# A change to a kernel

A Trainium2 kernel in Tile for eight cores. Each change is traced through the code before it is run; then its result is given, and at the end why.

## The inputs

From the reference program:

~~~python
D_MODEL = 1024
BATCH = 1
SEQ = 2048
DEPTH = 1
D_MIX = D_MODEL
A_HEADS = 4
A_HEAD_DIM = 128
A_WIDTH = A_HEADS * A_HEAD_DIM
CONV_K = 4
CHUNK = 64
B_Q_HEADS = 8
B_KV_HEADS = 2
B_HEAD_DIM = 64
B_GROUP = B_Q_HEADS // B_KV_HEADS
B_WIDTH = B_Q_HEADS * B_HEAD_DIM
B_KV_WIDTH = B_KV_HEADS * B_HEAD_DIM
WINDOW = 128
BLOCK = 128
IN_SIZES = (A_WIDTH, A_WIDTH, A_WIDTH, A_WIDTH, A_HEADS, A_HEADS,
            B_WIDTH, B_KV_WIDTH, B_KV_WIDTH, B_WIDTH)
IN_COLS = sum(IN_SIZES)
DEEPNORM_ALPHA = (2 * DEPTH) ** 0.25
DEEPNORM_BETA = (8 * DEPTH) ** -0.25
LN_EPS = 1e-5
RMS_EPS = 1e-6
L2_EPS = 1e-6
kernel_name = "hybrid_deltanet_swa_sink_alibi_deepnorm"
_drawn_inputs = setup_float32
def setup_float32(seed: int = 0) -> dict:
    key = jax.random.key(0)
    ks = jax.random.split(key, 10)
    x = jax.random.normal(ks[0], (BATCH, SEQ, D_MODEL), jnp.float32)
    col_scale = np.concatenate([
        np.ones(2 * A_WIDTH), np.full(A_WIDTH, DEEPNORM_BETA), np.ones(A_WIDTH + 2 * A_HEADS),
        np.ones(B_WIDTH + B_KV_WIDTH), np.full(B_KV_WIDTH, DEEPNORM_BETA), np.ones(B_WIDTH)]).astype(np.float32)
    w_in = jax.random.normal(ks[1], (DEPTH, D_MODEL, IN_COLS), jnp.float32) * (D_MODEL ** -0.5) * jnp.asarray(col_scale)
    conv_w = jax.random.normal(ks[2], (DEPTH, CONV_K, 3 * A_WIDTH), jnp.float32) * (CONV_K ** -0.5)
    a_log = jnp.log(jax.random.uniform(ks[3], (DEPTH, A_HEADS), jnp.float32, 1.0, 16.0))
    dt = jnp.exp(jax.random.uniform(ks[4], (DEPTH, A_HEADS), jnp.float32, math.log(1e-3), math.log(1e-1)))
    dt_bias = dt + jnp.log(-jnp.expm1(-dt))
    norm_w = 1.0 + 0.02 * jax.random.normal(ks[5], (DEPTH, A_HEAD_DIM), jnp.float32)
    sinks = 0.5 * jax.random.normal(ks[6], (DEPTH, B_Q_HEADS), jnp.float32)
    w_out = jax.random.normal(ks[7], (DEPTH, D_MIX, D_MODEL), jnp.float32) * (D_MIX ** -0.5) * DEEPNORM_BETA
    ln_g = 1.0 + 0.02 * jax.random.normal(ks[8], (DEPTH, D_MODEL), jnp.float32)
    ln_b = 0.02 * jax.random.normal(ks[9], (DEPTH, D_MODEL), jnp.float32)
    return {"x": x, "w_in": w_in, "conv_w": conv_w, "a_log": a_log, "dt_bias": dt_bias,
            "norm_w": norm_w, "sinks": sinks, "w_out": w_out, "ln_g": ln_g, "ln_b": ln_b}
def setup_float32(seed=0):
    import zlib
    import numpy as np
    out = dict(_drawn_inputs(seed))
    spreads = {}
    factors = {'norm_w': 23.83, 'sinks': 36.698, 'ln_g': 8.98, 'ln_b': 8.558}
    for name, (base, spread) in spreads.items():
        noise = np.random.default_rng([zlib.crc32(name.encode()), seed]).standard_normal(out[name].shape)
        drawn = base * np.exp(spread * noise) if base else spread * noise
        out[name] = __import__('jax').numpy.asarray(drawn.astype(out[name].dtype))
    for name, factor in factors.items():
        out[name] = (out[name] * factor).astype(out[name].dtype)
    return out
def setup_inputs():
    return {k: jnp.asarray(v).astype(jnp.bfloat16) for k, v in setup_float32(0).items()}
~~~

## The kernel

This version passes the check below.

~~~python
import contextlib
import numpy as np
import ml_dtypes
import concourse.bass as bass
import concourse.tile as tile
from concourse import mybir
from concourse.libnrt import PhysicalAddress
from concourse.replica_groups import get_dma_mask_from_physical, logical_to_physical_core_id
BF = mybir.dt.bfloat16
F32 = mybir.dt.float32
ACT = mybir.ActivationFunctionType
ALU = mybir.AluOpType
AX = mybir.AxisListType
PS = bass.MemoryType.PSUM
ALPHA = 2.0 ** 0.25
C_Q, C_K, C_V, C_ZA, C_B, C_QB, C_KB, C_VB, C_ZB, C_END = 0, 512, 1024, 1536, 2048, 2056, 2568, 2696, 2824, 3336
def input_shard_spec():
    return {}
def _tables():
    bf = ml_dtypes.bfloat16
    i = np.arange(128)
    lev = np.zeros((128, 5, 32), np.float32)
    s, c = (i % 32)[:, None], np.arange(32)[None, :]
    for n in range(5):
        b = 1 << n
        lev[:, n] = (s // (2 * b) == c // (2 * b)) & ((s // b) % 2 == 0) & ((c // b) % 2 == 1)
    q, k = i[:, None], i[None, :]
    big = -2.0 ** 30
    prev = np.where(k > q, -(q + 128.0 - k), big)
    cur = np.where(k <= q, -(q - k + 0.0), big)
    none = np.full((128, 128), big)
    dist = np.concatenate([np.concatenate([none, cur], 1), np.concatenate([prev, cur], 1)])
    return dict(lev=lev.astype(bf), dist=dist.astype(bf),
                flag=np.concatenate([np.zeros((128, 1)), np.ones((128, 1))]).astype(np.float32))
def kernel(tc, ins, outs):
    nc = tc.nc
    dram = {k: nc.inline_tensor(np.ascontiguousarray(v), name="tbl_" + k) for k, v in _tables().items()}
    x, w_in, conv_w = ins["x"], ins["w_in"], ins["conv_w"]
    out = outs[0]
    pid = nc.partition_id()
    PE, DVE, AC, PL, SP = nc.tensor, nc.vector, nc.scalar, nc.gpsimd, nc.sync
    with contextlib.ExitStack() as st:
        cst = st.enter_context(tc.tile_pool(name="cst", bufs=1))
        wk = st.enter_context(tc.tile_pool(name="wk", bufs=2))
        ps = st.enter_context(tc.tile_pool(name="ps", bufs=2, space=PS))
        pj = st.enter_context(tc.tile_pool(name="pj", bufs=4, space=PS))
        def P(tag, shape, name, dt=F32):
            if tag == "pj":
                return pj.tile(shape, dt, tag=tag, name=name)
            return ps.tile(shape, dt, tag=tag, name=name)
        def C(shape, name, dt=BF):
            return cst.tile(shape, dt, name=name)
        wo = C([128, 8, 1024], "wo")
        big = C([128, 4096], "big")
        w_sb = C([128, 8, C_END], "w_sb")
        wv = w_in[0].rearrange("(k p) c -> p k c", p=128)
        def wload(c0, c1):
            SP.dma_start(w_sb[:, :, c0:c1], wv[:, :, c0:c1])
        AC.dma_start(w_sb[:, 0:4, C_K:C_K + 256], wv[:, 0:4, C_K:C_K + 256])
        cw = C([48, 128], "cw")
        AC.dma_start(cw[:], conv_w[0].rearrange("j (t p) -> (j t) p", p=128))
        AC.preload_act_table_set("natural_log_exp_and_others")
        x_nat = C([128, 3, 1024], "x_nat")
        xr = x[0]
        for b in range(2):
            SP.dma_start(x_nat[:, 1 + b, :], xr[bass.ds(pid * 256 + 128 * b, 128), :])
        flag = C([128, 1], "flag", F32)
        SP.dma_start(flag[:], dram["flag"][bass.ds((pid > 0) * 128, 128), :])
        start = nc.s_assert_within((pid > 0) * (pid * 256 - 128), 0, 1664)
        SP.dma_start(x_nat[:, 0, :], xr[bass.ds(start, 128), :])
        SP.dma_start(w_sb[:, 4:8, C_K:C_K + 256], wv[:, 4:8, C_K:C_K + 256])
        w_ab = C([128, 8, 8], "w_ab")
        SP.dma_start(w_ab[:], wv[:, :, C_B:C_B + 8])
        def bcast(src, n, name, eng):
            t = C([128, n], name)
            eng.dma_start(t[:], src.partition_broadcast(128))
            return t
        alog = bcast(ins["a_log"][0], 4, "alog", AC)
        dtb = bcast(ins["dt_bias"][0], 4, "dtb", AC)
        sinks = bcast(ins["sinks"][0], 8, "sinks", AC)
        nw = C([128, 1], "nw")
        AC.dma_start(nw[:], ins["norm_w"][0].rearrange("(p o) -> p o", o=1))
        wload(C_K + 256, C_V)
        lev = C([128, 5, 32], "lev")
        SP.dma_start(lev[:], dram["lev"][:])
        dist = C([128, 2, 256], "dist")
        SP.dma_start(dist[:, 1], dram["dist"][128:256, :])
        SP.dma_start(dist[:, 0], dram["dist"][bass.ds((pid > 0) * 128, 128), :])
        for c0 in (C_V, C_V + 256):
            wload(c0, c0 + 256)
        wload(C_KB, C_ZB)
        wload(C_Q, C_Q + 512)
        wload(C_QB, C_KB)
        wload(C_ZB, C_END)
        wload(C_ZA, C_B)
        wov = ins["w_out"][0].rearrange("(t p) d -> p t d", p=128)
        SP.dma_start(wo[:, 4:8], wov[:, 4:8])
        lng = bcast(ins["ln_g"][0], 1024, "lng", SP)
        lnb = bcast(ins["ln_b"][0], 1024, "lnb", SP)
        st.enter_context(tc.manual_schedule(engines={mybir.EngineType.PE, mybir.EngineType.Activation}))
        zerob = C([128, 512], "zerob")
        PL.memset(zerob[:], 0.0)
        onesb = C([128, 128], "onesb")
        DVE.memset(onesb[:], 1.0)
        identb = C([128, 128], "identb")
        PL.affine_select(identb[:], onesb[:], [[1, 128]], ALU.is_equal, 0.0, base=0, channel_multiplier=-1)
        utri = C([128, 128], "utri")
        PL.affine_select(utri[:], onesb[:], [[1, 128]], ALU.is_ge, 0.0, base=0, channel_multiplier=-1)
        maskn = C([128, 128], "maskn", F32)
        PL.memset(maskn[:], 0.0)
        PL.affine_select(maskn[:], maskn[:], [[1, 128]], ALU.is_ge, -1e30, base=0, channel_multiplier=-1)
        meanb = C([128, 128], "meanb")
        DVE.memset(meanb[:], 1.0 / 128)
        eps = C([128, 3], "eps", F32)
        for j, v in enumerate((1e-6, 1e-5, 5.12e-10)):
            DVE.memset(eps[:, j:j + 1], v)
        Um = C([128, 8, 128], "Um")
        PL.memset(Um[:], 0.0)
        T64 = C([128, 8, 64], "T64")
        PL.memset(T64[:], 0.0)
        Ic = C([128, 32], "Ic")
        for q in range(4):
            qs = slice(32 * q, 32 * q + 32)
            PL.tensor_copy(Ic[qs], identb[qs, qs])
        vbb = C([128, 3, 2, 65], "vbb")
        PL.memset(vbb[:], 1.0)
        swap = C([128, 128], "swap")
        PL.tensor_copy(swap[:, 0:64], identb[:, 64:128])
        PL.tensor_copy(swap[:, 64:128], identb[:, 0:64])
        a_hi = float(np.float32(ml_dtypes.bfloat16(ALPHA)))
        aI = C([128, 2, 128], "aI")
        PL.tensor_scalar(aI[:, 0], identb[:], a_hi, None, ALU.mult)
        PL.tensor_scalar(aI[:, 1], identb[:], ALPHA - a_hi, None, ALU.mult)
        pwarm = P("pj", [128, 512], "pwarm")
        def warm(n):
            for _ in range(n):
                PE.matmul(pwarm[:], zerob[:, 0:128], zerob[:], start=True, stop=True)
        warm(7)
        pw = P("pj", [128, 48], "pw", BF)
        cwf = C([128, 48], "cwf", F32)
        diag_kv = wo[:, 0:4].rearrange("p t d -> p (t d)").rearrange("p (t j m) -> p t j m", t=8, j=4)
        diag_q = C([128, 4, 4, 128], "diag_q")
        def diag(t):
            return diag_q[:, t] if t < 4 else diag_kv[:, t - 4]
        def pool_diag(ts):
            for t in ts:
                for j in range(4):
                    PL.tensor_scalar(diag(t)[:, j], identb[:], cwf[:, 12 * j + t:12 * j + t + 1], None, ALU.mult)
        xT = C([128, 8, 384], "xT")
        for b in (1, 2, 0):
            for hf in range(2):
                pt = P(("dn", "po")[hf], [128, 4, 128], "pxt", BF)
                for k in range(4):
                    if k == 0 and b == 1:
                        warm(1)
                    PE.transpose(pt[:, k], x_nat[:, b, 512 * hf + 128 * k:512 * hf + 128 * k + 128], identb[:])
                if b == 1 and hf == 1:
                    PE.transpose(pw[:], cw[:], identb[0:48, 0:48])
                    DVE.tensor_copy(cwf[:], pw[:])
                dst = xT[:, 4 * hf:4 * hf + 4, 128 * b:128 * b + 128]
                if b == 0:
                    if hf:
                        DVE.tensor_scalar(dst, pt[:], flag[:, 0:1], None, ALU.mult)
                    else:
                        AC.activation(dst, pt[:], ACT.Copy, scale=flag[:, 0:1])
                elif hf:
                    DVE.tensor_copy(dst, pt[:])
                else:
                    AC.copy(dst, pt[:])
        for j in range(4):
            DVE.tensor_scalar(diag(4)[:, j], identb[:], cwf[:, 12 * j + 4:12 * j + 5], None, ALU.mult)
        pool_diag((8, 9, 10, 11))
        bias = C([128, 2, 2, 2, 2, 256], "bias")
        for b in range(2):
            for h in range(8):
                PL.tensor_scalar(bias[:, b, h // 4, h % 2, (h // 2) % 2], dist[:, b], 2.0 ** (-(h + 1)), None, ALU.mult)
        pool_diag((0, 1, 2, 3))
        nsink = C([128, 8], "nsink", F32)
        nwf = C([128, 1], "nwf", F32)
        qkvT = C([128, 12, 256], "qkvT")
        sq = C([128, 4, 256], "sq")
        pend = []
        def finish(t, acc):
            e = wk.tile([128, 256], F32, name="ez")
            AC.activation(e[:], acc, ACT.Tanh, scale=0.5)
            DVE.scalar_tensor_tensor(qkvT[:, t], e[:], 1.0, acc, ALU.add, ALU.mult)
            if 4 <= t < 8:
                DVE.tensor_tensor(sq[:, t - 4], qkvT[:, t], qkvT[:, t], ALU.mult)
        def conv(t, hT):
            pc = P("pj", [128, 256], "pc")
            for j in range(4):
                PE.matmul(pc[:], diag(t)[:, j], hT[:, j:j + 256], start=j == 0, stop=j == 3)
            finish(t, pc[:])
        def flush():
            while pend:
                conv(*pend.pop(0))
        def proj(t):
            ph = P("pj", [128, 259], "ph")
            for k in range(8):
                PE.matmul(ph[:], w_sb[:, k, 128 * t:128 * t + 128], xT[:, k, 125:384], start=k == 0, stop=k == 7)
            flush()
            hT = wk.tile([128, 260], BF, name="hT")
            (AC.copy if t in (1, 3, 4, 7) or t >= 8 else DVE.tensor_copy)(hT[:, 0:259], ph[:])
            pend.append((t, hT))
        kb = C([128, 384], "kb")
        kw = C([128, 384], "kw")
        qb = C([128, 4, 256], "qb")
        gz = C([128, 8, 256], "gz")
        def f_kb():
            pk = P("pj", [128, 384], "pkb")
            for k in range(8):
                PE.matmul(pk[:], w_sb[:, k, C_KB:C_VB], xT[:, k, :], start=k == 0, stop=k == 7)
            flush()
            DVE.tensor_copy(kb[:], pk[:])
        def f_vb():
            pv = P("pj", [128, 3, 128], "pvb")
            for b in range(3):
                for k in range(8):
                    PE.matmul(pv[:, b], xT[:, k, 128 * b:128 * b + 128], w_sb[:, k, C_VB:C_ZB], start=k == 0, stop=k == 7)
            DVE.tensor_scalar(vbb[:, :, :, 0:64], pv[:].rearrange("p b (k d) -> p b k d", k=2), 0.5, None, ALU.mult)
            pk = P("pj", [128, 384], "pkw")
            PE.matmul(pk[:], swap[:], kb[:], start=True, stop=True)
            AC.copy(kw[:], pk[:])
        def f_qb(i):
            pq = P("pj", [128, 256], "pqb")
            for k in range(8):
                PE.matmul(pq[:], w_sb[:, k, C_QB + 128 * i:C_QB + 128 * i + 128], xT[:, k, 128:384], start=k == 0, stop=k == 7)
            flush()
            AC.activation(qb[:, i], pq[:], ACT.Copy, scale=0.125)
        def f_z(t):
            pz = P("pj", [128, 256], "pzg")
            for k in range(8):
                c0 = C_ZA + 128 * t if t < 4 else C_ZB + 128 * (t - 4)
                PE.matmul(pz[:], w_sb[:, k, c0:c0 + 128], xT[:, k, 128:384], start=k == 0, stop=k == 7)
            flush()
            ez = wk.tile([128, 256], F32, name="ez")
            AC.activation(ez[:], pz[:], ACT.Tanh, scale=0.5)
            DVE.scalar_tensor_tensor(gz[:, t], ez[:], 1.0, pz[:], ALU.add, ALU.mult)
            if t < 4:
                PL.tensor_scalar(gz[:, t], gz[:, t], nwf[:, 0:1], None, ALU.mult)
        yT = C([128, 8, 256], "yT")
        swa = {}
        ytok = C([128, 2, 512], "ytok")
        later = []
        def D(key=None):
            for e in [e for e in later if key in (None, e[0])]:
                later.remove(e)
                e[1]()
        def f_s(b, kv):
            D()
            swa[b, kv] = [wk.tile([128, 4, 256], BF, name="Pn"), wk.tile([128, 4], F32, name="nm"), None]
            Pn, nm, _ = swa[b, kv]
            ss = [P("pj", [128, 2, 256], "s") for _ in range(2)]
            for g in range(2):
                PE.matmul(ss[g][:], identb[:], bias[:, b, kv, g], start=True, stop=False)
            for i2 in range(2):
                for g in range(2):
                    ks = kb if g == kv else kw
                    PE.matmul(ss[g][:, i2], qb[64 * g:64 * g + 64, 2 * kv + i2, 128 * b:128 * b + 128], ks[64 * g:64 * g + 64, 128 * b:128 * b + 256], start=False, stop=i2 == 1)
            for g in range(2):
                j = 2 * g
                mx = wk.tile([128, 2], F32, name="mx")
                DVE.tensor_reduce(mx[:], ss[g][:], AX.X, ALU.max)
                DVE.scalar_tensor_tensor(nm[:, j:j + 2], mx[:], -1.0, nsink[:, 4 * kv + j:4 * kv + j + 2], ALU.mult, ALU.min)
                for i2 in range(2):
                    later.append(((b, kv), lambda g=g, j=j, i2=i2: AC.activation(Pn[:, j + i2], ss[g][:, i2], ACT.Exp, bias=nm[:, j + i2:j + i2 + 1])))
        def f_t(b, kv):
            D((b, kv))
            Pn, nm, _ = swa[b, kv]
            pp = P("po" if b == 0 else "pj", [128, 2, 4, 128], "pp", BF)
            for kbk in range(2):
                for j in range(4):
                    PE.transpose(pp[:, kbk, j], Pn[:, j, 128 * kbk:128 * kbk + 128], identb[:])
            PT = wk.tile([128, 2, 4, 128], BF, name="PT")
            AC.copy(PT[:], pp[:])
            swa[b, kv][2] = PT
            DVE.tensor_tensor(nm[:], nm[:], nsink[:, 4 * kv:4 * kv + 4], ALU.subtract)
            AC.activation(nm[:], nm[:], ACT.Exp)
        def f_v(b, kv):
            Pn, nm, PT = swa[b, kv]
            pO = P("po" if b == 0 else "pj", [128, 4, 65], "pO")
            for j in range(4):
                for kbk in range(2):
                    PE.matmul(pO[:, j], PT[:, kbk, j], vbb[:, b + kbk, kv], start=kbk == 0, stop=kbk == 1)
            den = wk.tile([128, 4], F32, name="den")
            DVE.tensor_tensor(den[:], pO[:, :, 64], nm[:], ALU.add)
            DVE.reciprocal(den[:], den[:])
            DVE.tensor_tensor(ytok[:, b, 256 * kv:256 * kv + 256].rearrange("p (i g d) -> p g i d", i=2, g=2), pO[:, :, 0:64].rearrange("p (g i) d -> p g i d", g=2), den[:].rearrange("p (g i) -> p g i", g=2).unsqueeze(3).to_broadcast([128, 2, 2, 64]), ALU.mult)
        def f_y(b):
            py = P("po" if b == 0 else "dn", [128, 4, 128], "pyt", BF)
            for i in range(4):
                PE.transpose(py[:, i], ytok[:, b, 128 * i:128 * i + 128], identb[:])
            def fin_y():
                DVE.tensor_tensor(yT[:, 4:8, 128 * b:128 * b + 128], py[:], gz[:, 4:8, 128 * b:128 * b + 128], ALU.mult)
            if b:
                return fin_y
            fin_y()
        pys = {}
        def f_out(b, n, t):
            if t == 4:
                pys[b, n] = P("pj", [128, 512], "pyo")
            if t < 6:
                PE.matmul(pys[b, n][:], aI[:, t - 4], x_nat[:, 1 + b, 512 * n:512 * n + 512], start=t == 4, stop=False)
            else:
                t -= 2
                PE.matmul(pys[b, n][:], yT[:, t, 128 * b:128 * b + 128], wo[:, t, 512 * n:512 * n + 512], start=False, stop=False)
        def S(b, kv):
            return 1.1, lambda: f_s(b, kv)
        def Z(i):
            return 1.05, lambda: f_z(i)
        T = lambda b, kv: (0.55, lambda: f_t(b, kv))
        V = lambda b, kv: (0.3, lambda: f_v(b, kv))
        Q = lambda t: (1.5, lambda: proj(t))
        fills = [Q(t) for t in (8, 9, 10, 11)]
        fills += [(1.6, f_kb), (1.6, f_vb)]
        fills += [(1.05, lambda i=i: f_qb(i)) for i in range(4)]
        fills += [S(0, 0), Z(4), Z(5), Z(6), T(0, 0), S(0, 1), Z(7), V(0, 0), Q(0), T(0, 1), S(1, 0), Q(1), V(0, 1), Q(2), S(1, 1), T(1, 0), (0.3, lambda: f_y(0)), V(1, 0), Q(3), Z(0)]
        def F(t=1.0):
            while fills and t > 0:
                c, fn = fills.pop(0)
                fn()
                t -= c
        proj(4)
        pab = P("dn", [128, 2, 8], "pab")
        for c in range(2):
            for k in range(8):
                PE.matmul(pab[:, c], xT[:, k, 128 + 128 * c:256 + 128 * c], w_ab[:, k], start=k == 0, stop=k == 7)
        tt = C([128, 2, 8], "tt", F32)
        DVE.tensor_scalar(tt[:, :, 0:4], pab[:, :, 0:4], -1.0, None, ALU.mult)
        DVE.tensor_tensor(tt[:, :, 4:8], pab[:, :, 4:8], dtb[:].unsqueeze(1).to_broadcast([128, 2, 4]), ALU.add)
        pw2 = P("pj", [128, 48], "pw2", BF)
        PE.transpose(pw2[:], cw[:], identb[0:48, 0:48])
        cwf2 = C([128, 48], "cwf2", F32)
        DVE.tensor_copy(cwf2[:], pw2[:])
        def late_diag(t):
            for j in range(4):
                DVE.tensor_scalar(diag(t)[:, j], identb[:], cwf2[:, 12 * j + t:12 * j + t + 1], None, ALU.mult)
        late_diag(5)
        ab = C([128, 2, 8], "ab", F32)
        AC.activation(ab[:], tt[:], ACT.Abs)
        AC.activation(ab[:], ab[:], ACT.Exp, scale=-1.0)
        AC.activation(ab[:], ab[:], ACT.Ln, bias=1.0)
        sp = C([128, 2, 8], "sp", F32)
        DVE.scalar_tensor_tensor(sp[:], tt[:], 0.0, ab[:], ALU.max, ALU.add)
        ea = C([128, 4], "ea", F32)
        AC.activation(ea[:], alog[:], ACT.Exp)
        gg = C([128, 2, 4], "gg", F32)
        DVE.scalar_tensor_tensor(gg[:], sp[:, :, 4:8], -1.0, ea[:].unsqueeze(1).to_broadcast([128, 2, 4]), ALU.mult, ALU.mult)
        g3 = C([128, 2, 8], "g3")
        gr = C([128, 8], "gr", F32)
        ggf = gg[:].rearrange("p c h -> p (c h)")
        DVE.tensor_copy(g3[:, 0], ggf)
        DVE.tensor_tensor(gr[:], ggf, g3[:, 0], ALU.subtract)
        DVE.tensor_copy(g3[:, 1], gr[:])
        late_diag(6)
        proj(5)
        late_diag(7)
        proj(6)
        pG = P("dn", [128, 2, 8], "pG")
        for j in range(2):
            PE.matmul(pG[:, 0], utri[:], g3[:, j], start=j == 0, stop=j == 1)
        for j in range(2):
            PE.matmul(pG[:, 1], onesb[:], g3[:, j], start=j == 0, stop=j == 1)
        G = C([128, 2, 8], "G", F32)
        DVE.tensor_copy(G[:], pG[:])
        beta = C([128, 8], "beta", F32)
        AC.activation(beta[:].rearrange("p (c h) -> p c h", c=2), sp[:, :, 0:4], ACT.Exp, scale=-1.0)
        eGl = C([128, 8], "eGl", F32)
        DVE.tensor_tensor(eGl[:], G[:, 1], G[:, 0], ALU.subtract)
        AC.activation(eGl[:], eGl[:], ACT.Exp)
        neG = C([128, 8], "neG", F32)
        AC.activation(neG[:], G[:, 0], ACT.Exp)
        DVE.tensor_scalar(neG[:], neG[:], -1.0, None, ALU.mult)
        gt = C([128, 8], "gt", F32)
        AC.activation(gt[:], G[:, 1], ACT.Exp)
        AC.activation(nsink[:].rearrange("p (k g i) -> p k g i", k=2, g=2), sinks[:].rearrange("p (k i g) -> p k g i", k=2, i=2), ACT.Copy, scale=-1.0)
        AC.activation(nwf[:], nw[:], ACT.Copy, scale=0.5)
        gI = C([128, 8, 128], "gI")
        for u in range(8):
            PL.tensor_scalar(gI[:, u], identb[:], gt[:, u:u + 1], None, ALU.mult)
        Gm = big[:, 0:2048].bitcast(F32).rearrange("p (u t) -> p u t", u=8)
        qf = C([128, 8, 128], "qf")
        for hf in range(2):
            pb = P("po", [128, 4, 128], "pb")
            for i in range(4):
                for j in range(2):
                    PE.matmul(pb[:, i], g3[:, j, 4 * hf + i:4 * hf + i + 1].to_broadcast([128, 128]), utri[:], start=j == 0, stop=j == 1)
            us = slice(4 * hf, 4 * hf + 4)
            AC.activation(qf[:, us], pb[:], ACT.Exp)
            for i in range(4):
                u = 4 * hf + i
                DVE.scalar_tensor_tensor(Gm[:, u], pb[:, i], G[:, 0, u:u + 1], maskn[:], ALU.subtract, ALU.add)
        AT = big[:, 2048:3072].rearrange("p (u t) -> p u t", u=8)
        E = big[:, 3072:4096].rearrange("p (u t) -> p u t", u=8)
        proj(7)
        F(0.1)
        for hf in range(2):
            AC.activation(E[:, 4 * hf:4 * hf + 4], Gm[:, 4 * hf:4 * hf + 4], ACT.Exp)
        F(0.1)
        pss = P("dn", [128, 8], "pss")
        for h in range(4):
            for c in range(2):
                PE.matmul(pss[:, 4 * c + h:4 * c + h + 1], sq[:, h, 128 * c:128 * c + 128], onesb[:, 0:1], start=True, stop=True)
        f = C([128, 8], "f", F32)
        DVE.tensor_scalar(f[:], pss[:], 4e-6, None, ALU.add)
        ss = C([128, 8], "ss", F32)
        DVE.tensor_copy(ss[:], pss[:])
        DVE.reciprocal(f[:], f[:])
        DVE.tensor_tensor(f[:], f[:], beta[:], ALU.mult)
        kds = C([128, 8], "kds", F32)
        DVE.tensor_tensor(kds[:], f[:], eGl[:], ALU.mult)
        for hf in range(2):
            pk = P("po", [128, 4, 128], "pk")
            for h in range(4):
                kk = qkvT[:, 4 + h, 128 * hf:128 * hf + 128]
                PE.matmul(pk[:, h], kk, kk, start=True, stop=True)
            for h in range(4):
                u = 4 * hf + h
                if hf == 0:
                    DVE.scalar_tensor_tensor(AT[:, u], pk[:, h], f[:, u:u + 1], E[:, u], ALU.mult, ALU.mult)
                else:
                    AC.activation(AT[:, u], pk[:, h], ACT.Copy, scale=f[:, u:u + 1])
            if hf:
                DVE.tensor_tensor(AT[:, 4:8], AT[:, 4:8], E[:, 4:8], ALU.mult)
        ATd = C([128, 8, 32], "ATd")
        for q in range(4):
            qs = slice(32 * q, 32 * q + 32)
            DVE.tensor_copy(ATd[qs], AT[qs, :, qs])
        L = C([128, 5, 8, 32], "L")
        def mask(n):
            DVE.tensor_tensor(L[:, n], ATd[:], lev[:, n].unsqueeze(1).to_broadcast([128, 8, 32]), ALU.mult)
        mask(0)
        Uc = C([128, 8, 32], "Uc")
        Tc = C([128, 8, 32], "Tc")
        DVE.tensor_tensor(Uc[:], Ic[:].unsqueeze(1).to_broadcast([128, 8, 32]), L[:, 0], ALU.subtract)
        for n in range(1, 5):
            mask(n)
        F(4.0)
        def tiles(fn):
            for u in range(8):
                for q in range(4):
                    fn(u, slice(32 * q, 32 * q + 32))
        pT = P("dn", [128, 8, 32], "pT")
        tiles(lambda u, qs: PE.matmul(pT[qs, u], Uc[qs, u], Ic[qs], start=True, stop=True))
        AC.copy(Tc[:], pT[:])
        kd = C([128, 8, 128], "kd")
        R = C([128, 8, 256], "R")
        def kside(hf):
            pkt = P("po", [128, 4, 128], "pkt", BF)
            us = slice(4 * hf, 4 * hf + 4)
            for h in range(4):
                PE.transpose(pkt[:, h], qkvT[:, 4 + h, 128 * hf:128 * hf + 128], identb[:])
            for h in range(4):
                u = 4 * hf + h
                AC.activation(R[:, u, 128:256], pkt[:, h], ACT.Copy, scale=neG[:, u:u + 1])
            DVE.tensor_tensor(kd[:, us], pkt[:], kds[:, us].unsqueeze(2).to_broadcast([128, 4, 128]), ALU.mult)
        def vside(hf):
            pvt = P("po", [128, 4, 128], "pvt", BF)
            us = slice(4 * hf, 4 * hf + 4)
            for h in range(4):
                PE.transpose(pvt[:, h], qkvT[:, 8 + h, 128 * hf:128 * hf + 128], identb[:])
            DVE.tensor_tensor(R[:, us, 0:128], pvt[:], kn[:, us].unsqueeze(2).to_broadcast([128, 4, 128]), ALU.mult)
        QK = C([128, 8, 128], "QK")
        qdT = C([128, 8, 128], "qdT")
        def qside(hf):
            pq = P("po", [128, 4, 128], "pq")
            us = slice(4 * hf, 4 * hf + 4)
            for h in range(4):
                PE.matmul(pq[:, h], qkvT[:, 4 + h, 128 * hf:128 * hf + 128], qkvT[:, h, 128 * hf:128 * hf + 128], start=True, stop=True)
            DVE.tensor_tensor(QK[:, us], pq[:], E[:, us], ALU.mult)
            PL.tensor_tensor(qdT[:, us], qkvT[:, 0:4, 128 * hf:128 * hf + 128], qf[:, us], ALU.mult)
        kn = C([128, 8], "kn", F32)
        I32 = mybir.dt.int32
        hs = C([128, 8], "hs", F32)
        yr = C([128, 8], "yr", F32)
        ti = C([128, 8], "ti", F32)
        DVE.tensor_scalar(hs[:], ss[:], 0.25, 1e-6, ALU.mult, ALU.add)
        DVE.tensor_scalar(ti[:].bitcast(I32), hs[:].bitcast(I32), 1, None, ALU.arith_shift_right)
        DVE.tensor_scalar(yr[:].bitcast(I32), ti[:].bitcast(I32), -1, 0x5f3759df, ALU.mult, ALU.add)
        for _ in range(3):
            DVE.tensor_tensor(ti[:], yr[:], yr[:], ALU.mult)
            DVE.tensor_tensor(ti[:], ti[:], hs[:], ALU.mult)
            DVE.tensor_scalar(ti[:], ti[:], -0.5, 1.5, ALU.mult, ALU.add)
            DVE.tensor_tensor(yr[:], yr[:], ti[:], ALU.mult)
        DVE.tensor_tensor(kn[:], yr[:], hs[:], ALU.mult)
        Y = C([128, 8, 32], "Y")
        for n in range(1, 5):
            F(1.1)
            pY = P("dn", [128, 8, 32], "pY")
            tiles(lambda u, qs: PE.matmul(pY[qs, u], L[qs, n, u], Tc[qs, u], start=True, stop=True))
            AC.copy(Y[:], pY[:])
            D()
            F(1.1 if n != 2 else 1.2)
            D()
            if n == 2:
                kside(0)
                kside(1)
            pZ = P("dn", [128, 8, 32], "pZ")
            pZt = P("dn", [128, 8, 32], "pZt")
            tiles(lambda u, qs: PE.matmul(pZ[qs, u], Uc[qs, u], Y[qs, u], start=True, stop=True))
            tiles(lambda u, qs: PE.matmul(pZt[qs, u], Y[qs, u], Uc[qs, u], start=True, stop=True))
            DVE.tensor_tensor(Tc[:], Tc[:], pZ[:], ALU.subtract)
            DVE.tensor_tensor(Uc[:], Uc[:], pZt[:], ALU.subtract)
            if n == 4:
                for q in range(4):
                    qs = slice(32 * q, 32 * q + 32)
                    DVE.tensor_copy(Um[qs, :, qs], Uc[qs])
                DVE.tensor_copy(T64[0:32, :, 0:32], Tc[0:32])
                DVE.tensor_copy(T64[32:64, :, 32:64], Tc[32:64])
            if n == 3:
                vside(0)
            if n == 4:
                vside(1)
        F(1.1)
        pY = P("dn", [128, 8, 32], "pY5")
        for u in range(8):
            for q in (0, 2):
                a, b = slice(32 * q, 32 * q + 32), slice(32 * q + 32, 32 * q + 64)
                PE.matmul(pY[b, u], AT[a, u, b], Tc[a, u], start=True, stop=True)
        for q in (1, 3):
            qs = slice(32 * q, 32 * q + 32)
            AC.activation(Y[qs], pY[qs], ACT.Copy, scale=-1.0)
        D()
        F(1.1)
        pZ = P("dn", [128, 8, 32], "pZ5")
        pZt = P("dn", [128, 8, 32], "pZt5")
        for u in range(8):
            PE.matmul(pZ[32:64, u], Uc[32:64, u], Y[32:64, u], start=True, stop=True)
        for u in range(8):
            for q in (0, 2):
                a, b = slice(32 * q, 32 * q + 32), slice(32 * q + 32, 32 * q + 64)
                PE.matmul(pZt[a, u], Y[b, u], Uc[b, u], start=True, stop=True)
        DVE.tensor_copy(T64[32:64, :, 0:32], pZ[32:64])
        for q in (0, 2):
            a = slice(32 * q, 32 * q + 32)
            AC.copy(Um[a, :, 32 * q + 32:32 * q + 64], pZt[a])
        F(1.1)
        Y6 = C([128, 8, 64], "Y6")
        pY = P("dn", [128, 8, 64], "pY6")
        for u in range(8):
            PE.matmul(pY[64:128, u], AT[0:64, u, 64:128], T64[0:64, u], start=True, stop=True)
        AC.activation(Y6[64:128], pY[64:128], ACT.Copy, scale=-1.0)
        F(1.1)
        pZt = P("dn", [128, 8, 64], "pZt6")
        for u in range(8):
            PE.matmul(pZt[0:64, u], Y6[64:128, u], Um[64:128, u, 64:128], start=True, stop=True)
        AC.copy(Um[0:64, :, 64:128], pZt[0:64])
        F(0.8)
        SP.dma_start(wo[:, 0:4], wov[:, 0:4])
        for u in range(8):
            PL.tensor_scalar(E[:, u], E[:, u], f[:, u:u + 1], None, ALU.mult)
        uw = C([128, 8, 256], "uw")
        for i in range(4):
            pu = P(("dn", "po")[i % 2], [128, 2, 256], "pu")
            for j in range(2):
                PE.matmul(pu[:, j], Um[:, 2 * i + j], R[:, 2 * i + j], start=True, stop=True)
            if i % 2:
                DVE.tensor_copy(uw[:, 2 * i:2 * i + 2], pu[:])
            else:
                AC.copy(uw[:, 2 * i:2 * i + 2], pu[:])
        B1 = C([128, 4, 128], "B1")
        A1 = C([128, 4, 128], "A1")
        A2T = C([128, 4, 128], "A2T")
        pA = P("dn", [128, 4, 128], "pA")
        for h in range(4):
            PE.matmul(pA[:, h], kd[:, h], uw[:, h, 128:256], start=True, stop=False)
            PE.matmul(pA[:, h], identb[:], gI[:, h], start=False, stop=True)
        AC.copy(A1[:], pA[:])
        pA2 = P("dn", [128, 4, 128], "pA2")
        for h in range(4):
            PE.matmul(pA2[:, h], uw[:, 4 + h, 128:256], kd[:, 4 + h], start=True, stop=False)
            PE.matmul(pA2[:, h], identb[:], gI[:, 4 + h], start=False, stop=True)
        DVE.tensor_copy(A2T[:], pA2[:])
        pB = P("po", [128, 4, 128], "pB")
        for h in range(4):
            PE.matmul(pB[:, h], kd[:, h], uw[:, h, 0:128], start=True, stop=True)
        AC.copy(B1[:], pB[:])
        F(0.2)
        mine = C([128, 4, 2, 128], "mine")
        pAs = P("dn", [128, 4, 128], "pAs")
        pBs = P("dn", [128, 4, 128], "pBs")
        for h in range(4):
            PE.matmul(pAs[:, h], A1[:, h], A2T[:, h], start=True, stop=True)
        for h in range(4):
            PE.matmul(pBs[:, h], A2T[:, h], B1[:, h], start=True, stop=False)
            PE.matmul(pBs[:, h], kd[:, 4 + h], uw[:, 4 + h, 0:128], start=False, stop=True)
        DVE.tensor_copy(mine[:, :, 0], pAs[:])
        AC.copy(mine[:, :, 1], pBs[:])
        every = w_sb[:, :, 512:1536]
        with tc.collective(replica_groups=[list(range(8))], shared_outs=[every], sems=1) as cc:
            inc = cc.remote_dma_broadcast_einops(every, mine[:].rearrange("p h e d -> p (h e d)"), remote_sem=cc.sems[0], repeat="R p f -> S p R f")
            cc.wait_inc(cc.sems[0], inc, acquire=[every])
        D()
        F(99)
        flush()
        q2 = C([128, 4, 256], "q2")
        QpT = C([128, 2, 4, 128], "QpT")
        Q2T = C([128, 4, 128], "Q2T")
        def q_prime(c):
            pQ = P("dn", [128, 4, 128], "pQ")
            for h in range(4):
                PE.matmul(pQ[:, h], uw[:, 4 * c + h, 128:256], QK[:, 4 * c + h], start=True, stop=True)
            DVE.tensor_tensor(QpT[:, 0] if c == 0 else Q2T[:], pQ[:], qdT[:, 4 * c:4 * c + 4], ALU.add)
        f_z(1)
        qside(1)
        qside(0)
        f_t(1, 1)
        q_prime(1)
        f_z(2)
        q_prime(0)
        pQ = P("dn", [128, 4, 128], "pQ3")
        for h in range(4):
            PE.matmul(pQ[:, h], A1[:, h], Q2T[:, h], start=True, stop=True)
        AC.copy(QpT[:, 1], pQ[:])
        f_z(3)
        AC.preload_act_table_set("natural_log_exp_and_others")
        PL.tensor_scalar(q2[:], qkvT[:, 0:4], 0.016384, None, ALU.mult)
        PL.tensor_tensor(q2[:], q2[:], qkvT[:, 0:4], ALU.mult)
        po = []
        for c in range(2):
            p = P("po", [128, 4, 128], "poacc")
            PE.matmul(p[:], zerob[:, 0:128], zerob[:], start=True, stop=False)
            for h in range(4):
                PE.matmul(p[:, h], uw[:, 4 * c + h, 0:128], QK[:, 4 * c + h], start=False, stop=False)
                if c:
                    PE.matmul(p[:, h], B1[:, h], Q2T[:, h], start=False, stop=False)
            po.append(p)
        outs_b = [(b, n, t) for b in range(2) for ts in ((4, 5), range(6, 10)) for n in range(2) for t in ts]
        def part(k):
            for _ in range(k):
                if outs_b:
                    f_out(*outs_b.pop(0))
        S = big[:].rearrange("p (r h d) -> p r h d", r=8, h=4)
        PL.memset(S[:, 0], 0.0)
        ev = every.rearrange("p r (h e d) -> p r h e d", h=4, e=2)
        DVE.tensor_copy(S[:, 1], ev[:, 0, :, 1])
        for r in range(1, 7):
            pa = P("dn", [128, 2, 128], "pSa")
            for h in range(2):
                PE.matmul(pa[:, h], ev[:, r, h, 0], S[:, r, h], start=True, stop=True)
            DVE.tensor_tensor(S[:, r + 1, 0:2], pa[:], ev[:, r, 0:2, 1], ALU.add)
            pb = P("dn", [128, 2, 128], "pSb")
            if r == 1:
                f_v(1, 1)
            else:
                part(1)
            for h in range(2):
                PE.matmul(pb[:, h], ev[:, r, 2 + h, 0], S[:, r, 2 + h], start=True, stop=False)
                PE.matmul(pb[:, h], identb[:], ev[:, r, 2 + h, 1], start=False, stop=True)
            AC.copy(S[:, r + 1, 2:4], pb[:])
            if r == 1:
                part(1)
        part(2)
        st.enter_context(tc.manual_schedule(engines={mybir.EngineType.DVE}))
        Sin = C([128, 4, 128], "Sin")
        DVE.tensor_copy(Sin[:].rearrange("p h d -> p (h d)").unsqueeze(1), S.rearrange("p r h d -> p r (h d)")[:, bass.ds(pid, 1)])
        f_y(1)()
        fin = C([128, 2, 1024], "fin")
        pr = {}
        def o_in(b):
            for h in range(4):
                PE.matmul(po[b][:, h], Sin[:, h], QpT[:, b, h], start=False, stop=h == 3)
        def o_sq(b):
            osq = wk.tile([128, 4, 128], BF, name="osq")
            AC.activation(osq[:], po[b][:], ACT.Square)
            og = wk.tile([128, 4, 128], BF, name="og")
            DVE.tensor_tensor(og[:], po[b][:], gz[:, 0:4, 128 * b:128 * b + 128], ALU.mult)
            pr[b] = P("dn", [128, 4, 128], "pr")
            PE.matmul(pr[b][:], meanb[:], q2[:, :, 128 * b:128 * b + 128], start=True, stop=False)
            return osq, og
        def o_rms(b, osq, og, parts=1):
            lr = wk.tile([128, 4, 128], F32, name="lr")
            rs = wk.tile([128, 4, 128], BF, name="rs")
            todo = []
            w = 4 // parts
            for i in range(parts):
                hs_ = slice(w * i, w * i + w)
                AC.activation(lr[:, hs_], pr[b][:, hs_], ACT.Ln, bias=eps[:, 2:3])
                AC.activation(rs[:, hs_], lr[:, hs_], ACT.Exp, scale=-0.5)
                todo.append(lambda hs_=hs_: DVE.tensor_tensor(yT[:, hs_, 128 * b:128 * b + 128], og[:, hs_], rs[:, hs_], ALU.mult))
            return lambda: [fn() for fn in todo]
        st6, rs2 = {}, {}
        def y_mm(b, n, ts=range(4)):
            for t in ts:
                PE.matmul(pys[b, n][:], yT[:, t, 128 * b:128 * b + 128], wo[:, t, 512 * n:512 * n + 512], start=False, stop=t == 3)
        def y_sum(b, n):
            if n == 0:
                st6[b] = wk.tile([128, 2, 6], F32, name="st6")
            DVE.bn_stats(st6[b][:, n], pys[b, n][:])
        def y_stat(b, early):
            mv = wk.tile([128, 2], F32, name="mv")
            DVE.bn_aggr(mv[:], st6[b][:])
            rstd = wk.tile([128, 1], F32, name="rstd")
            AC.activation(rstd[:], mv[:, 1:2], ACT.Ln, bias=eps[:, 1:2])
            AC.activation(rstd[:], rstd[:], ACT.Exp, scale=-0.5)
            nb = wk.tile([128, 2], F32, name="nb")
            DVE.tensor_scalar(nb[:, 0:1], mv[:, 0:1], -1.0, None, ALU.mult)
            tt0 = None
            if early:
                tt0 = wk.tile([128, 512], F32, name="tt0")
                DVE.scalar_tensor_tensor(tt0[:], pys[b, 0][:], nb[:, 0:1], lng[:, 0:512], ALU.add, ALU.mult)
            AC.activation(nb[:, 1:2], rstd[:], ACT.Copy, scale=nb[:, 0:1])
            if early:
                early()
            return tt0, rstd, nb
        def y_fin(b, tt0, rstd, nb):
            for n in ((1,) if tt0 is not None else (0, 1)):
                ns = slice(512 * n, 512 * n + 512)
                xn = wk.tile([128, 512], BF, name="xn")
                AC.activation(xn[:], pys[b, n][:], ACT.Identity, bias=nb[:, 1:2], scale=rstd[:, 0:1])
                if tt0 is not None:
                    DVE.scalar_tensor_tensor(fin[:, b, 0:512], tt0[:], rstd[:, 0:1], lnb[:, 0:512], ALU.mult, ALU.add)
                DVE.tensor_tensor(xn[:], xn[:], lng[:, ns], ALU.mult)
                DVE.tensor_tensor(fin[:, b, ns], xn[:], lnb[:, ns], ALU.add)
        o_in(0)
        s0 = o_sq(0)
        part(2)
        PE.matmul(pr[0][:], meanb[:], s0[0][:], start=False, stop=True)
        o_rms(0, *s0, parts=2)()
        o_in(1)
        s1 = o_sq(1)
        while len(outs_b) > 12:
            part(1)
        part(2)
        y_mm(0, 0, (0, 1))
        y_mm(0, 1, (0, 1))
        y_mm(0, 0, (2, 3))
        y_sum(0, 0)
        PE.matmul(pr[1][:], meanb[:], s1[0][:], start=False, stop=True)
        fin1 = o_rms(1, *s1)
        y_mm(0, 1, (2, 3))
        y_sum(0, 1)
        part(99)
        a0 = y_stat(0, fin1)
        y_mm(1, 0)
        y_mm(1, 1)
        y_fin(0, *a0)
        y_sum(1, 0)
        y_sum(1, 1)
        a1 = y_stat(1, False)
        y_fin(1, *a1)
        gath = w_sb[:, :, 1288:3336]
        ov = out[0].rearrange("(r b p) d -> b p r d", b=2, p=128)
        pieces = [(0, 0, 256), (0, 256, 512), (0, 512, 768), (0, 768, 1024), (1, 0, 256), (1, 256, 512), (1, 512, 768), (1, 768, 1024)]
        with tc.collective(replica_groups=[list(range(8))], shared_outs=[gath], sems=8) as cc:
            for arm in tc.SwitchCoreId([mybir.EngineType.Pool, mybir.EngineType.SP], n=256):
                rank = arm.logical % 8
                cores = [PhysicalAddress.from_phys(logical_to_physical_core_id(arm.logical - rank + r, arm.node_id_4), node_id=arm.node_id_4) for r in range(8)]
                masks = [get_dma_mask_from_physical(c.phys, cores[0].phys) for c in cores]
                if rank == 0:
                    cc.wait_entry_barrier(synchronizes=[gath])
                    SP.dma_start(ov[0][:, 0], fin[:, 0])
                for n, (b, c0, c1) in enumerate(pieces):
                    bs = slice(1024 * b + c0, 1024 * b + c1)
                    if rank:
                        cc.remote_dma(gath[:, rank, bs], fin[:, b, c0:c1], remote_sem=cc.sems[n], pid=cores[0].pnc, routing_id=cores[0].rid, dma_engine_mask=masks[rank])
                    else:
                        if n == 4:
                            SP.dma_start(ov[1][:, 0], fin[:, 1])
                        cc.wait_inc(cc.sems[n], sum(m.bit_count() for m in masks[1:]), acquire=[gath[:, 1:8, bs]])
                        SP.dma_start(ov[b][:, 1:8, c0:c1], gath[:, 1:8, bs])
~~~

## The check

Each version is built for the chip and then run in the instruction-level simulator with its race detector on. The run must end, and the outputs must be finite and agree with the reference within bounds. A version can fail by a data race, a semaphore race, a deadlock, NaN or inf, wrong values, a read of memory that it has not written, or a refusal by the build. The simulator fills memory that was never written with NaN and refuses most reads of bytes that still belong to an earlier tile. Tile gives a tile its slot at its first write; tiles of one tag take their slots in the order in which the code first writes them, while other ready work may be reordered; a deadlock over slots is found when the kernel is built.

## Change 1, to the kernel above

~~~diff
--- before.py
+++ after.py
@@ -636,8 +636,9 @@
         DVE.tensor_copy(S[:, 1], ev[:, 0, :, 1])
         for r in range(1, 7):
             pa = P("dn", [128, 2, 128], "pSa")
+            s_in = (lambda h: S[:, r, h]) if r > 1 else (lambda h: ev[:, 0, h, 1])
             for h in range(2):
-                PE.matmul(pa[:, h], ev[:, r, h, 0], S[:, r, h], start=True, stop=True)
+                PE.matmul(pa[:, h], ev[:, r, h, 0], s_in(h), start=True, stop=True)
             DVE.tensor_tensor(S[:, r + 1, 0:2], pa[:], ev[:, r, 0:2, 1], ALU.add)
             pb = P("dn", [128, 2, 128], "pSb")
             if r == 1:
@@ -645,7 +646,7 @@
             else:
                 part(1)
             for h in range(2):
-                PE.matmul(pb[:, h], ev[:, r, 2 + h, 0], S[:, r, 2 + h], start=True, stop=False)
+                PE.matmul(pb[:, h], ev[:, r, 2 + h, 0], s_in(2 + h), start=True, stop=False)
                 PE.matmul(pb[:, h], identb[:], ev[:, r, 2 + h, 1], start=False, stop=True)
             AC.copy(S[:, r + 1, 2:4], pb[:])
             if r == 1:
@@ -662,7 +663,11 @@
                 PE.matmul(po[b][:, h], Sin[:, h], QpT[:, b, h], start=False, stop=h == 3)
         def o_sq(b):
             osq = wk.tile([128, 4, 128], BF, name="osq")
-            AC.activation(osq[:], po[b][:], ACT.Square)
+            if b:
+                AC.activation(osq[:], po[b][:], ACT.Square)
+            else:
+                for hs_ in (slice(0, 2), slice(2, 4)):
+                    AC.activation(osq[:, hs_], po[b][:, hs_], ACT.Square)
             og = wk.tile([128, 4, 128], BF, name="og")
             DVE.tensor_tensor(og[:], po[b][:], gz[:, 0:4, 128 * b:128 * b + 128], ALU.mult)
             pr[b] = P("dn", [128, 4, 128], "pr")
@@ -700,8 +705,6 @@
                 tt0 = wk.tile([128, 512], F32, name="tt0")
                 DVE.scalar_tensor_tensor(tt0[:], pys[b, 0][:], nb[:, 0:1], lng[:, 0:512], ALU.add, ALU.mult)
             AC.activation(nb[:, 1:2], rstd[:], ACT.Copy, scale=nb[:, 0:1])
-            if early:
-                early()
             return tt0, rstd, nb
         def y_fin(b, tt0, rstd, nb):
             for n in ((1,) if tt0 is not None else (0, 1)):
@@ -710,12 +713,15 @@
                 AC.activation(xn[:], pys[b, n][:], ACT.Identity, bias=nb[:, 1:2], scale=rstd[:, 0:1])
                 if tt0 is not None:
                     DVE.scalar_tensor_tensor(fin[:, b, 0:512], tt0[:], rstd[:, 0:1], lnb[:, 0:512], ALU.mult, ALU.add)
+                    if b == 0:
+                        fin1()
                 DVE.tensor_tensor(xn[:], xn[:], lng[:, ns], ALU.mult)
                 DVE.tensor_tensor(fin[:, b, ns], xn[:], lnb[:, ns], ALU.add)
         o_in(0)
         s0 = o_sq(0)
-        part(2)
-        PE.matmul(pr[0][:], meanb[:], s0[0][:], start=False, stop=True)
+        part(1)
+        for hs_ in (slice(0, 2), slice(2, 4)):
+            PE.matmul(pr[0][:, hs_], meanb[:], s0[0][:, hs_], start=False, stop=hs_.start == 2)
         o_rms(0, *s0, parts=2)()
         o_in(1)
         s1 = o_sq(1)
@@ -726,18 +732,18 @@
         y_mm(0, 1, (0, 1))
         y_mm(0, 0, (2, 3))
         y_sum(0, 0)
+        y_mm(0, 1, (2, 3))
         PE.matmul(pr[1][:], meanb[:], s1[0][:], start=False, stop=True)
-        fin1 = o_rms(1, *s1)
-        y_mm(0, 1, (2, 3))
         y_sum(0, 1)
         part(99)
-        a0 = y_stat(0, fin1)
+        a0 = y_stat(0, True)
+        fin1 = o_rms(1, *s1)
         y_mm(1, 0)
         y_mm(1, 1)
         y_fin(0, *a0)
         y_sum(1, 0)
         y_sum(1, 1)
-        a1 = y_stat(1, False)
+        a1 = y_stat(1, True)
         y_fin(1, *a1)
         gath = w_sb[:, :, 1288:3336]
         ov = out[0].rearrange("(r b p) d -> b p r d", b=2, p=128)
~~~

### Trace

1. The diff, hunk by hunk.
 - Scan loop: `s_in(h)` replaces `S[:, r, h]` as the moving operand of the `pSa` and `pSb` matmuls. At r = 1 it is `ev[:, 0, h, 1]`, a view of `w_sb`. Tag `dn` is unchanged.
 - `o_sq`: for b = 0 the Square into `osq` is done in two halves of two heads, reading `po[0]`.
 - `y_stat`: the call `early()` is deleted. `early` now only gates `tt0`.
 - `y_fin`: with `tt0` present and b == 0, `fin1()` is called between the `fin[:, b, 0:512]` write and the `xn` multiply.
 - Main sequence, first part: `part(2)` becomes `part(1)`, and the `pr[0]` matmul on `osq` is split into two halves.
 - Main sequence, second part: `y_mm(0, 1, (2, 3))` moves ahead of the `pr[1]` matmul. `fin1 = o_rms(1, *s1)` moves below `y_stat(0, True)`. `y_stat(1, True)` replaces `y_stat(1, False)`.

2. Scan operand. Does `ev[:, 0, h, 1]` hold what `S[:, 1, h]` held? The kept line `DVE.tensor_copy(S[:, 1], ev[:, 0, :, 1])` copies exactly that, bf16 to bf16, shape [128, 128] per head. The trips at r = 1 take h = 0, 1 and then 2, 3 from `ev`. The trip at r = 2 reads `S[:, 2, h]`, written by the DVE add (heads 0 and 1) and `AC.copy` (heads 2 and 3) at r = 1. The last trip, r = 6, reads `S[:, 6]` and writes `S[:, 7]`. The lambdas are called within the same trip, so the late binding of `r` does no harm. `ev` is a view of `every`, which `cc.wait_inc(..., acquire=[every])` acquired, and `ev[:, r, h, 0]` already came from it. Closed. `S[:, 1]` is still written for the `Sin` copy at pid 1.

3. Split Square. `osq[:, 0:2]` and `osq[:, 2:4]` together cover [128, 4, 128], and `po[0]` is complete after `o_in(0)`. Both halves run on ScalarE. Closed.

4. Split accumulation in `pr[0]`. The opening matmul, `PE.matmul(pr[b][:], meanb[:], q2[...], start=True, stop=False)`, writes all 512 fp32 columns of one bank. The first half then adds columns 0 to 255 with start=False and the second adds columns 256 to 511 with start=False, stop=True. The Trainium skill's PSUM page says that a matmul without `first_mm` adds where the written bit is set, and the opening matmul set it on all 512 columns. Stop has no observable effect on the bits by the same page. `o_rms(0, parts=2)` reads halves after those writes. Closed.

5. Counts of `outs_b`. It starts at 24, 12 per b. The r loop takes 2 `part` calls less one at r = 1 (only the final `part(1)`), then five more for r = 2 to 6, giving 6, and `part(2)` gives 8, so 16 remain. `part(1)` now leaves 15, where the old line left 14. The `while len(outs_b) > 12` loop runs three times and leaves 12. `part(2)` issues t = 4 and t = 5 for (1, 0), leaving 10, and `part(99)` drains those. All of (0, n) is issued before `y_mm(0, 0, ...)`. The `pj` tag therefore takes its four `pyo` tiles in the same order as before. Closed.

6. Moved `y_mm(0, 1, (2, 3))`. It reads `yT[:, 2:4, 0:128]`, written by `o_rms(0, ...)()`, whose lambdas are called on the spot. `y_sum(0, 1)` still comes after it. Closed.

7. `pr[1]` and its reader. `PE.matmul(pr[1][:], ...)` is issued before `y_stat(0, True)` and so before `o_rms(1, *s1)` reads it. On ScalarE the order becomes the `rstd` work for b = 0, then Ln and Exp for b = 1. Nothing before them on that queue depends on the latter. The `lr` and `rs` tags have two buffers, with one earlier use each. No cycle shows.

8. Who writes `yT[:, 0:4, 128:256]`, and when? The writer is the deferred list in `o_rms`: `todo.append(lambda ...: DVE.tensor_tensor(yT[:, hs_, 128 * b:128 * b + 128], ...))`. With b = 1 and parts = 1, hs_ is slice(0, 4). Nothing is emitted until `fin1()` is called. In the old code `y_stat(0, fin1)` made that call through `early()`, ahead of `y_mm(1, 0)`.

9. The order in the new code:
 - `a0 = y_stat(0, True)`, which calls nothing deferred;
 - `fin1 = o_rms(1, *s1)`, which emits only Ln and Exp;
 - `y_mm(1, 0)` and `y_mm(1, 1)`;
 - `y_fin(0, *a0)`, whose loop calls `fin1()`.
 The first matmul of `y_mm(1, 0)` is t = 0 with lhsT `yT[:, 0, 128:256]`, n = 0. The last of `y_mm(1, 1)` is t = 3 with `yT[:, 3, 128:256]`. All eight are traced before the writer.

10. Could some other line have filled those bytes? `yT` is `C([128, 8, 256], "yT")`, in the pool with bufs=1, with no memset. Its other writers are `f_y(0)` and `f_y(1)`, on t = 4 to 7, and `o_rms(0)`, on t = 0 to 3 in columns 0 to 127. None touches t = 0 to 3 in columns 128 to 255. Could Tile order the read behind the later write? Dependencies are recorded as instructions are traced, so a read traced first makes the later write wait for it. The write cannot supply the read, and PE and DVE are under manual schedule besides. This stays open as a fault: eight matmuls read bytes that were never written, on every core and every schedule.

11. Consequence. The never-written bytes are NaN in the simulator. They would flow through `pys[1, n]` into `bn_stats` and `fin[:, 1]`. The read itself comes before any NaN in a result, so it is the earlier event.

12. The rest of `y_fin` and `y_stat`. For b = 0, `fin1()` runs once, since the loop has only n = 1. For b = 1 the `tt0` path writes `fin[:, 1, 0:512]` by the DVE pair and `fin[:, 1, 512:1024]` through `xn`, and the two halves cover the row. `lng` and `lnb` are loaded early. The first write of `tt0` for b = 1 takes its second buffer. Nothing new fails here.

13. Weighing. The scan operand, the split halves, the counts and the queue orders all close. One fault remains and does not depend on timing: `y_mm(1, 0)` is issued ahead of `fin1()`, the only writer of `yT[:, 0:4, 128:256]`. The forecast is a failure as a read of unwritten memory. If the simulator only reported the value that follows, it would appear as NaN, which is the second possibility.

Verdict before the run: it reads memory that it has not written, or goes out of bounds (chance of passing: 3 in 100).

### Result

The version read memory that it had not written, or went out of bounds.

~~~text
concourse.bass_interp.WorkerFailure: Worker process crashed during simulation: 1 (exit code 1), 2 (exit code 1), 3 (exit code 1), 4 (exit code 1), 5 (exit code 1), 6 (exit code 1), 7 (exit code 1), 8 (exit code 1)
Worker 1 raised RuntimeError: Attempt to read data for sbuf tensor yT_325 (id: 46) accessed memory that's uninitialized
(The other workers' errors are in this exception's `raised`, and on stderr.)
~~~

## Trying a fix

Step 9 found this fault: the tensor `yT_325` (id 46) in the message of worker 1 is `yT`, read by `y_mm(1, 0)` before `fin1()` writes it; all eight workers crash alike. Placing both `y_mm` calls after `y_fin(0, *a0)` supplies the bytes and keeps the new DVE order.

~~~diff
--- before.py
+++ after.py
@@ -739,7 +739,7 @@
         a0 = y_stat(0, True)
         fin1 = o_rms(1, *s1)
+        y_fin(0, *a0)
         y_mm(1, 0)
         y_mm(1, 1)
-        y_fin(0, *a0)
         y_sum(1, 0)
         y_sum(1, 1)
~~~

The write of `yT[:, 0:4, 128:256]` is now traced before its eight readers, so they wait for it. `y_fin` emits nothing on PE, so every engine's own order stays the same. `fin1()` needs only `og` and `rs`, both issued earlier, and `pys[1, n]` is complete before `y_sum(1, n)`. No tile or count is added. The remaining risk is a second fault behind the crash, in the split `pr[0]` sums or the second `tt0`; none shows. Chance of passing: 93 in 100.

The patched version passed the check.

The run confirms that tracing the write before the two `y_mm` calls removes the refused read and that no further fault shows in the check; the patched version was not run on a chip. The patch cures the fault and adds no order beyond that need. It gives up neither an overlap nor a part of the change. Calling `fin1()` just ahead of `y_mm(1, 0)` would also do, but would lose its new place after the `fin[:, b, 0:512]` write.

## Why change 1 failed

Tile orders accesses from each tile's access history, so a write traced later can only be made to wait for the earlier read. Before the change, `early()` inside `y_stat(0, fin1)` placed the write first. By the code a chip would be harmed too: the projection would take stale SBUF bytes in place of the block's DeltaNet output (not run).

The trace in hindsight. Steps 8 to 10 decided it: the deferred lambda, the call order and the lack of any other writer of those bytes. The pass of the patched version bears out the call order.

Step 13's doubt between an unwritten read and NaN is settled by the message: the read is refused.

To carry over. When a call that runs a list of deferred writes is moved, find every instruction that needs the values those writes supply and check that the call still comes before it in the code; creating the closure writes nothing.
